# A change to a kernel

A Trainium2 kernel in Tile. Each change is traced through the code before it is run; then its result is given, and at the end why.

## The inputs

From the reference program:

~~~python
D_MODEL = 1024
BATCH = 1
SEQ = 256
DEPTH = 1
M_HEADS = 4
M_HEAD_DIM = D_MODEL // (2 * M_HEADS)
M_CHUNK = 64
CONV_W = 4
A_HEADS = 8
A_KV_GROUPS = 2
A_HPG = A_HEADS // A_KV_GROUPS
A_HEAD_DIM = D_MODEL // (2 * A_HEADS)
CMP_BLOCK = 32
CMP_STRIDE = 16
SEL_BLOCK = 64
SEL_TOP_N = 16
WINDOW = 512
Q_BLOCK = 128
FORCED_BONUS = 1e3
NUM_BUCKETS = 32
MAX_DISTANCE = 128
N_EXPERTS = 32
TOP_K = 4
D_EXPERT = D_MODEL
SWIGLU_LIMIT = 7.0
SWIGLU_ALPHA = 1.702
EXPERT_ROWS = 128
EPS = 1e-6
D_MIX = M_HEADS * M_HEAD_DIM + A_HEADS * A_HEAD_DIM
SPLIT_SIZES = (
    M_HEADS * M_HEAD_DIM,
    M_HEADS * M_HEAD_DIM,
    M_HEADS * M_HEAD_DIM,
    M_HEADS * M_HEAD_DIM,
    M_HEADS,
    M_HEADS,
    A_HEADS * A_HEAD_DIM,
    A_KV_GROUPS * A_HEAD_DIM,
    A_KV_GROUPS * A_HEAD_DIM,
    A_KV_GROUPS * A_HEAD_DIM,
    A_KV_GROUPS * A_HEAD_DIM,
    A_KV_GROUPS * A_HEAD_DIM,
    A_KV_GROUPS * A_HEAD_DIM,
    A_HEADS * 3,
)
D_IN = sum(SPLIT_SIZES)
IDX_DIM = 64
def setup_inputs(seed=0):
    out = dict(first_inputs(seed))
    for name, value in second_inputs(seed + 1).items():
        if name != "x":
            out[name + "_2"] = value
    return out
def setup_inputs(seed=0):
    import zlib
    import numpy as np
    out = dict(_drawn_inputs(seed))
    spreads = {}
    factors = {'g_post_ffn': 4.075,
     'pos_cmp_k': 200.0,
     'b_router': 4.311,
     'b_up': 8.0,
     'b_down': 8.0,
     'ada_b_2': 8.0,
     'q_norm_g_2': 8.0,
     'k_norm_g_2': 8.0,
     'idx_k_ln_g_2': 83.279,
     'idx_k_ln_b_2': 200.0,
     'conv_b_2': 8.0,
     'd_skip_2': 5.772,
     'ssm_norm_g_2': 3.676,
     'a_log_2': 29.384}
    for name, (base, spread) in spreads.items():
        noise = np.random.default_rng([zlib.crc32(name.encode()), seed]).standard_normal(out[name].shape)
        drawn = base * np.exp(spread * noise) if base else spread * noise
        out[name] = jnp.asarray(drawn.astype(out[name].dtype))
    for name, factor in factors.items():
        out[name] = (out[name] * factor).astype(out[name].dtype)
    return out
~~~

## The kernel

This version passes the check below. Parts that the changes do not touch are left out, as marked.

~~~python
import numpy as np
from collections import deque
from contextlib import ExitStack
import concourse.bass as bass
import concourse.tile as tile
from concourse import mybir
F32 = mybir.dt.float32
F32R = mybir.dt.float32r
BF = mybir.dt.bfloat16
I32 = mybir.dt.int32
U32 = mybir.dt.uint32
AF = mybir.ActivationFunctionType
OP = mybir.AluOpType
AX = mybir.AxisListType
PSUM = bass.MemoryType.PSUM
DRAM = bass.MemoryType.DRAM
ET = mybir.EngineType
EPS = 1e-6
S, D = 256, 1024
# ... lines 20 to 126 left out
NE = 32
class Stream:
    def __init__(self, nc, loads):
        self.nc, self.loads = nc, loads
        self.free, self.tiles, self.next, self.until = deque(), {}, 0, {}
# ... lines 132 to 135 left out
    def pump(self):
        while self.free and self.next < len(self.loads):
# ... lines 138 to 140 left out
            a, b, src = self.loads[self.next]
# ... lines 142 to 146 left out
    def get(self, n):
        return self.tiles[n][0]
    def done(self, n):
        self.free.append(self.tiles.pop(n)[1])
        self.pump()
class Flow:
    def __init__(self, nc, spl, psum, queues, pe, engines, ahead=3):
        self.nc, self.spl, self.psum, self.ahead = nc, spl, psum, ahead
        self.queues = {n: deque() for n in queues}
        self.rest, self.done, self.pend, self.owners = {}, set(), [], []
        self.pe, self.engines, self.bias = pe, engines, 0.0
# ... lines 158 to 179 left out
        for _ in range(n):
# ... lines 181 to 187 left out
    def halves(self, parts, after=None):
# ... lines 189 to 194 left out
        def first():
# ... lines 196 to 206 left out
        return first, second, lambda: self.wait(L[1]) or [H, L[0]]
# ... lines 208 to 227 left out
        while any(p is not None for p in self.pend):
# ... lines 229 to 231 left out
    def early(self, blocks, n, bias=0.0):
# ... lines 233 to 237 left out
        ws = [next(blocks) for _ in range(n)]
# ... lines 239 to 248 left out
    def group(self, name, n, products, then, blocks, before=None):
# ... lines 250 to 254 left out
        for j, (parts, after) in enumerate(blocks):
# ... lines 256 to 266 left out
def block_loads(w, c0, c1, ka, kn=8):
    v = w.rearrange("(k p) c -> p k c", p=128)
    return [(ka, c1 - c0, v[:, k:k + ka, c0:c1]) for k in range(0, kn, ka)]
def build(tc, A, out):
    nc = tc.nc
    ACT, SP = nc.scalar, nc.sync
    PE = Load(nc.tensor, PE_PRICES)
    V, G = (Load(e, p, lambda: PE.t) for e, p in ((nc.vector, DVE_PRICES), (nc.gpsimd, POOL_PRICES)))
    top = ExitStack()
    top.enter_context(tc.manual_schedule())
    con = top.enter_context(tc.tile_pool(name="con", bufs=1))
# ... lines 278 to 284 left out
    loads, at = [], {}
    def plan(name, ls):
        at[name] = range(len(loads), len(loads) + len(ls))
# ... lines 288 to 304 left out
        at[n] = []
# ... lines 306 to 336 left out
    ws = Stream(nc, loads)
# ... lines 338 to 359 left out
    def par(n):
        return cut(n, (PK, PK0, pk) if n in PK else (PK1, 0, [None, part.get("pk1")]))
# ... lines 362 to 366 left out
    ident = cs("ident")
# ... lines 368 to 372 left out
        for _ in range(3):
# ... lines 374 to 399 left out
        e.tensor_tensor(s_, s_, z, op=OP.mult)
# ... lines 401 to 411 left out
    modc = con.tile([128, 48], F32, name="modc")
    mod2c = con.tile([128, 24], F32, name="mod2c")
    sc = con.tile([128, 16], F32, name="sc")
    def silu_c(pool):
        th = pool.tile([128, 16], F32, name="th_c")
# ... lines 417 to 419 left out
        V.tensor_scalar(sc, th, 0.5, None, op0=OP.mult)
# ... lines 421 to 441 left out
    def row_of(out, col, tiles, back=None):
        for j0 in range(0, 8, 4):
            t = yield from tiles(f"prow{j0}")
            for j in range(4):
                PE.transpose(t[:, 128 * j:128 * j + 128], col[:, j0 + j:j0 + j + 1].to_broadcast([128, 128]), ident)
            yield
            ev(out[:, 128 * j0:128 * j0 + 512], t)
            if back:
                back(f"prow{j0}")
    def at_once(f):
        def g(name):
            return f(name)
            yield
        return g
# ... lines 456 to 496 left out
    def convolve(t, free, dst, sb, pre, cw, cb):
        th = sb.tile([128, 2, 256], F32, name="cth", tag="cth")
# ... lines 499 to 524 left out
    def cols(src, sb):
        y = sb.tile([128, 2, 256], F32R, name="yk", tag="cy", bufs=2)
        def first():
# ... lines 528 to 533 left out
    def block2(ss=None):
        bk = ExitStack()
        sb = bk.enter_context(tc.tile_pool(name="b2", bufs=1))
        spl = bk.enter_context(tc.tile_pool(name="spl2", bufs=1))
        ps = bk.enter_context(tc.tile_pool(name="p2", bufs=2, space=PSUM))
# ... lines 539 to 543 left out
        V.t = G.t = PE.t = 0.0
        lane, done, until = fl.lane, fl.done, fl.until
# ... lines 546 to 554 left out
        first = fl.early(blocks("idx", 4, par("w_dt").rearrange("p (k c) -> p k c", k=8)), 3, 9.0)
# ... lines 556 to 560 left out
        rp = T("posf", [128, 2])
# ... lines 562 to 706 left out
        def head_norm(t, h0, n, g):
            s2 = T("hn", [128, 2, n], bufs=2, tag=f"hn{n}")
            jk = [T("hjk", [128, 512], bufs=2) for _ in range(2)]
# ... lines 710 to 819 left out
        def cb_lane():
            for q in range(4):
                p = PB("pcb")
                PE.matmul(p[:, 0:256], bcT[:, q, 0:128], bcT[:, 4 + q], start=True, stop=True)
                PE.matmul(p[:, 256:384], bcT[:, q, 128:256], bcT[:, 4 + q, 128:256], start=True, stop=True,
                          skip_group_check=True)
# ... lines 826 to 851 left out
        def ssm_lane():
# ... lines 853 to 855 left out
            for c in range(16 + 2):
                if c < 16:
# ... lines 858 to 861 left out
                    for j in range(2):
                        PE.matmul(t1[:, 256:512], slr, ahl[:, 0, j, 2 * c:2 * c + 2, None].to_broadcast([128, 2, 128]),
                                  start=j == 0, stop=False, skip_group_check=True)
                        PE.matmul(t1[:, 256:512], onr, vc[:, 1, j].rearrange("p h l -> p (h l)"), start=False, stop=j == 1,
                                  skip_group_check=True)
# ... lines 867 to 874 left out
                if 0 < c < 17:
                    e = E.pop(c - 1)
                    t = Y[c - 1] = PB("pys")
                    for k in range(2):
                        h = 2 * (c - 1) + k
                        o = t[64 * k:64 * k + 64]
                        PE.matmul(o[:, 0:256], xc[:, 0, 64 * h:64 * h + 64], e[:, 0:2, k], start=True, stop=False,
                                  skip_group_check=True)
                        PE.matmul(o[:, 128:256], xc[:, 1, 64 * h:64 * h + 64], e[:, 2, k], start=False, stop=True,
                                  skip_group_check=True)
# ... lines 885 to 899 left out
        def za_lane(g):
            def f(t, free):
                while "cb" not in done:
                    yield
                th = [scratch(), scratch()]
# ... lines 905 to 942 left out
        def zs_lane(g):
            def f(t, free):
# ... lines 945 to 948 left out
                th = [zsl[0][:, 2 * g + c] for c in range(2)]
# ... lines 950 to 991 left out
        def branch(name, src, n, ready, after=None):
            i0, m = at[name][0], len(at[name])
            t, yks = [], []
            def mm(k, m_, w):
# ... lines 996 to 1000 left out
                for c in range(4):
                    cc = 4 * m_ + c
                    for n_, (wi, hi) in enumerate(PASS):
                        PE.matmul(t[cc // 2][:, 256 * (cc % 2):256 * (cc % 2) + 256], w[wi][:, 128 * c:128 * c + 128],
                                  yk[hi], start=k == 0 and n_ == 0 and cc % 2 == 0, stop=k == n - 1 and n_ == 2,
                                  skip_group_check=True)
                if after and k == n - 1 and m_ == 1:
                    after(t)
            for k in range(n):
                raw = ws.get(i0 + k // 2)
                ready(k)
                yk = cols(src[:, k], sb)
                for m_ in range(2):
                    w = fl.halves([raw[:, k % 2, 512 * m_:512 * m_ + 512]],
                                  (lambda k=k: ws.done(i0 + k // 2)) if k % 2 and m_ else None)
# ... lines 1016 to 1023 left out
        gg = T("gg3", [128, D], tag="cbm")
        lane("a", row_of(gg, mod2c[:, 16:24], at_once(PA)))
# ... lines 1026 to 1030 left out
        i0 = at["wo2"][0]
        def merge(k):
# ... lines 1033 to 1035 left out
            ACT.copy(yk[0][:, k], u)
        def mm(k, m_, w):
            if k == 0:
                to.append([(PB if m_ else PA)("pout") for i in range(2)])
            for i in range(2):
                for n_, (wi, hi) in enumerate(PASS):
                    PE.matmul(to[m_][i], yk[hi][:, k, 128 * i:128 * i + 128], w[wi], start=k == 0 and n_ == 0,
                              stop=k == 7 and n_ == 2)
            if k == 7:
                sl = slice(512 * m_, 512 * m_ + 512)
                for i in range(2):
# ... lines 1047 to 1049 left out
                    SP.dma_start(ov_[:, i, sl], xt[:, i, sl])
        for b in range(16):
            m_, k = divmod(b, 8)
            j = i0 + b // 4
            w = fl.halves([ws.get(j)[:, b % 4]], (lambda j=j: ws.done(j)) if b % 4 == 3 else None)
            fl.step(w, lambda w, k=k, m_=m_: mm(k, m_, w))
            for a in {1: (0, 1), 8: ()}.get(b, (b,)) if 0 < b < 9 else ():
# ... lines 1057 to 1063 left out
    ar = big.enter_context(tc.tile_pool(name="ar", bufs=1))
    AR = lambda j, name, shape, dt=F32: ar.tile(shape, dt, name=name, tag=f"s{j}")
    LAST = at["idx"][0]
    give = lambda *js: ws.add(ar, [f"s{j}" for j in js], LAST)
# ... lines 1068 to 1071 left out
    sb = b1.enter_context(tc.tile_pool(name="b1", bufs=1))
    spl = b1.enter_context(tc.tile_pool(name="spl", bufs=1))
    ps = b1.enter_context(tc.tile_pool(name="p1", bufs=1, space=PSUM))
    PG = lambda name: ps.tile([128, 512], F32, name=name, tag="g", bufs=4)
    PA = lambda name: ps.tile([128, 512], F32, name=name, tag="a", bufs=2)
    PY = lambda name: ps.tile([128, 512], F32, name=name, tag="y")
    PB = lambda name: ps.tile([128, 512], F32, name=name, tag="b")
    b0 = ExitStack()
    se = b0.enter_context(tc.tile_pool(name="b0", bufs=1, side="right"))
    TL = lambda name, shape, dt=F32, bufs=1, tag=None: sb.tile(shape, dt, name=name, tag=tag or name, bufs=bufs)
    T = lambda name, shape, dt=F32, bufs=1, tag=None: se.tile(shape, dt, name=name, tag=tag or name, bufs=bufs)
    ws.add(wA, WA)
    give(10)
    fl = Flow(nc, spl, ps, "abcdef", PE, (V, G))
    lane, done, until = fl.lane, fl.done, fl.until
# ... lines 1087 to 1090 left out
    ACT.dma_start(oh, A["cst1"][:32, OH:OH + 384])
    ACT.dma_start(relb, A["rel_bias"])
    silu_c(sb)
    wc = AR(5, "wc", [128, 2, 16, 64])
    kz = AR(7, "pcT", [128, 8, 256])
    pcT = kz
    G.memset(pcT, 0.0)
    xn = AR(2, "xn", [128, 2, D])
# ... lines 1099 to 1101 left out
    norm_rows(xn, xt, ss, sb)
# ... lines 1103 to 1106 left out
    def bu_lane():
        bu, bh = AR(8, "bu", [128, 1024]), AR(9, "bh", [128, 3, 512], BF)
        for q in range(4):
            SP.dma_start(bu[32 * q:32 * q + 32, 0:512], A["b_up"][:, 512 * q:512 * q + 512])
        for _ in range(4):
            yield
        for j in range(3):
            V.tensor_copy(e96[32 * j:32 * j + 32], ident[:32, :32])
# ... lines 1115 to 1118 left out
            if j < 2:
                ACT.copy(bu[:, 512:1024], bh[:, j])
# ... lines 1121 to 1125 left out
        V.tensor_reduce(sel, ident.rearrange("p (g e) -> p e g", g=4), axis=AX.X, op=OP.add)
    t = PY("pmod")
    xT = AR(9, "xTn", [128, 8, 256])
# ... lines 1129 to 1133 left out
    ACT.copy(w8[:, :256], tb[:8, :256])
    d8 = dr.tile([8, 384], F32, name="d8")
    ACT.dma_start(d8, w8)
    for j in range(8):
        mod_part(t, f"ada0{j}", j, 0, 4, j == 0, j == 7)
        if 1 < j < 6:
            for k in (2 * j - 4, 2 * j - 3):
                ev(xT[:, k], xk(k))
    t2 = PB("pmodT")
    m = mod_rows(t, sb)
    mod_T(m, t2)
    mod_out(t2, modc[:, 0:16], par("b_ada")[:, 0:16], 4)
    a1 = T("a1", [128, 8])
    V.scalar_tensor_tensor(a1, modc[:, 8:16], 1.0, par("g_pre_mix"), op0=OP.add, op1=OP.mult)
    hs = [AR(3 + j, f"h{j}", [128, 8, 256], F32R) for j in range(2)]
    first = fl.early(blocks("qa", 4), 3)
    hk = h_halves(hs, lambda k: xT[:, k], a1, modc[:, 0:8], lambda: T("hf", [128, 256], bufs=2))
    bias = AR(0, "bias", [128, 8, 256])
    trev = AR(6, "trev", [128, 8, 256])
    def bias_lane():
        ACT.dma_start(part["cst1"], A["cst1"][:, :OH])
        yield
        ACT.dma_start(part["pk1"], A["pk1"])
# ... lines 1157 to 1159 left out
        for _ in range(3):
            yield
        yield from load_rest()
        ACT.dma_start(wc.rearrange("p a b c -> p (a b c)"), A["w_cmp"])
        for _ in range(BL):
# ... lines 1165 to 1171 left out
    kz = AR(1, "kz", [128, 2, 2, 2, 256])
# ... lines 1173 to 1188 left out
    def qa_lane(t, free):
        qo["qa"] = AR(2, "qo", [128, 2, 1024])
# ... lines 1191 to 1194 left out
    def kv_blocks():
        for j, (p, after) in enumerate(blocks("kva", 2)):
# ... lines 1197 to 1204 left out
    def kv_lane(t, free):
        for br in range(2):
            src = t[1][:, 256 * br:256 * br + 256]
            for g in range(2):
                for o in range(2):
                    (ACT.copy if o else V.tensor_copy)(kz[64 * o:64 * o + 64, br, o, g], src[64 * g:64 * g + 64])
# ... lines 1211 to 1216 left out
        V.tensor_scalar(gate, gate, 0.5, 0.5, op0=OP.mult, op1=OP.add)
        for i, n in enumerate(("pos_k", "pos_v")):
            for g in range(2):
                for b in range(2):
                    base = t[0][64 * g:64 * g + 64, 256 * i + b:256 * i + b + 1]
                    v = bass.AP(tensor=base.tensor, offset=base.offset, ap=[list(base.ap[0]), [2, 16], [16, 15]])
                    V.tensor_tensor(xcmp[i][64 * b:64 * b + 64, :, g], v,
                                    par(n)[64 * b:64 * b + 64, :, None].to_broadcast([64, 16, 15]), op=OP.add)
# ... lines 1225 to 1227 left out
    def cmp_lane():
# ... lines 1229 to 1233 left out
        for l in range(16):
            PE.matmul(t[:30, 64:128], xcmp[1][:, l].rearrange("p g i -> p (g i)"), wc[:, 1, l], start=l == 0, stop=l == 15,
                      skip_group_check=True)
# ... lines 1237 to 1244 left out
        for i in range(2):
            for c in range(4):
                PE.matmul(tt[i][:, 2 * c:2 * c + 2, :N[i]], qo["q"][:, c, 128 * i:128 * i + 128],
                          kcz[:, :, 15 * (c // 2):15 * (c // 2) + N[i]], start=i == 0 and c == 0, stop=True,
                          skip_group_check=True)
# ... lines 1250 to 1275 left out
        for i in R:
            for h0 in (0, 4):
                t = PB("pcT")
                for h in range(4):
                    PE.transpose(t[:30, 128 * h:128 * h + 128], sc_[i][:, h0 + h], ident)
# ... lines 1281 to 1284 left out
    def att_lane():
        units = [(h, br) for h in range(8) for br in range(2)]
        n = len(units)
        P, M, S, W, X = {}, {}, {}, {}, {}
        ty = None
        qaT = qo["q"]
        for k in range(n + 3):
            u = k - 3
            if 0 <= u:
                h, br = units[u]
                if h % 2 == 0 and br == 0:
                    ty = PY("py")
# ... lines 1297 to 1299 left out
                PE.matmul(o[:, 0:256], vtok[:, br, 0, 64 * g:64 * g + 64], pT[:, 0:256], start=br == 0, stop=False,
                          skip_group_check=True)
                PE.matmul(o[:, 128:256], vtok[:, br, 1, 64 * g:64 * g + 64], pT[:, 256:384], start=False, stop=False,
                          skip_group_check=True)
            if 0 <= k - 2 < n:
                t = W[k - 2] = PA("pPT")
                p = P.pop(k - 2)
                for j in range(3):
                    PE.transpose(t[:, 128 * j:128 * j + 128], p[:, 128 * j:128 * j + 128], ident)
            if k < n:
# ... lines 1310 to 1312 left out
                PE.matmul(t[:, 128:384], qaT[:, h // 2, 128:256], kz[:, br, h % 2, h // 4, :], start=True, stop=True,
                          skip_group_check=True)
            if 0 <= k - 1 < n:
                m = M[k - 1]
                for i, (a, b) in enumerate(((0, 128), (128, 384))):
                    ACT.activation(P[k - 1][:, a:b], P[k - 1][:, a:b], AF.Exp, bias=m[:, i:i + 1], accum_out=m[:, 2 + i:3 + i])
            if 0 <= u and units[u][0] % 2 and units[u][1]:
# ... lines 1320 to 1322 left out
                for hh in (h - 1, h):
                    PE.matmul(ty[64 * (hh % 2):64 * (hh % 2) + 64, 0:256], vcm, pcT[:, hh], start=False, stop=True,
                              skip_group_check=True)
# ... lines 1326 to 1336 left out
            if 0 <= k - 1 < n:
# ... lines 1338 to 1340 left out
                for i, (a, b) in enumerate(((0, 128), (128, 384))):
# ... lines 1342 to 1344 left out
            if 0 <= k - 2 < n:
                x = X[k - 2] = T("pT", [128, 384], bufs=2)
                ACT.copy(x, W.pop(k - 2)[:, :384])
# ... lines 1348 to 1352 left out
    def put_y(c, v):
        if yc[0] is None:
            yc[:] = [AR(8 + j, f"yc{j}", [128, 8, 256], F32R) for j in range(2)]
        n = v.shape[-1]
        o = 0
        ACT.copy(yc[0][:, c, o:o + n], v)
        V.tensor_tensor(yc[1][:, c, o:o + n], v, yc[0][:, c, o:o + n], op=OP.subtract)
        done.add(("y", c))
    qk = AR(6, "qk", [128, 8, 256])
    cw = par("conv_qk").rearrange("p (j c) -> p j c", j=4)
# ... lines 1363 to 1373 left out
        G.tensor_scalar(og, og, 0.5, 0.5, op0=OP.mult, op1=OP.add)
# ... lines 1375 to 1378 left out
    def if_products(t, w, j):
        for k in range(8):
            for n, (wi, hi) in enumerate(PASS):
                PE.matmul(t[0][:64, :256], w[wi][:, 64 * k:64 * k + 64], hs[hi][:, k], start=k == 0 and n == 0,
                          stop=k == 7 and n == 2)
    def if_lane(t, free):
        while "pcT" not in done:
            yield
        gr = AR(5, "gr", [4, 8, 256])
        bif = par("b_if")
        ig, fx, u, z, z2, s_, cum, am = (gr[:, i] for i in range(8))
# ... lines 1390 to 1397 left out
        V.tensor_scalar(z, u, 2.0, None, op0=OP.add)
        V.reciprocal(z, z)
        G.tensor_tensor(z, z, u, op=OP.mult)
        yield from log1p_from(s_, z, z2, G)
        G.tensor_scalar(fx, fx, 0.0, None, op0=OP.min)
        yield
        G.tensor_scalar(s_, s_, -2.0, None, op0=OP.mult)
        G.tensor_tensor(fx, s_, fx, op=OP.add)
# ... lines 1406 to 1410 left out
        V.tensor_tensor(am, ig, cum, op=OP.subtract)
        V.tensor_tensor_scan(ig, am, z, -3.0e38, OP.max, OP.add)
        V.tensor_tensor(cum, cum, ig, op=OP.add)
        yield
        t = PB("pam")
        for j, src in enumerate((am, cum)):
            for i in range(2):
                PE.transpose(t[:, (2 * j + i) * 4:(2 * j + i) * 4 + 4], src[:, 128 * i:128 * i + 128], ident[:4, :4])
# ... lines 1419 to 1422 left out
    def mlstm_lane():
# ... lines 1424 to 1427 left out
        for hp in range(2):
            tb = PB("pRb")
            for j in range(2):
                h = 2 * hp + j
                PE.matmul(tb[:, 256 * j:256 * j + 256], ident[0:4, h:h + 1].to_broadcast([4, 128]), ig, start=j == 0, stop=True,
                          skip_group_check=True)
# ... lines 1434 to 1445 left out
            for j in range(2):
# ... lines 1447 to 1449 left out
                PE.matmul(tq[:, 256:384], qk[:, 4 + h, 128:256], qk[:, h, 128:256], start=True, stop=True, skip_group_check=True)
# ... lines 1451 to 1458 left out
                PE.matmul(nm[:, 1], w[:, j, 128:256], vext[:, 0, h], start=True, stop=False, skip_group_check=True)
                PE.matmul(nm[:, 1], w[:, j, 256:384], vext[:, 1, h], start=False, stop=True, skip_group_check=True)
# ... lines 1461 to 1471 left out
        ws.add(wB, [f"b{j}" for j in range(NB)], LAST)
# ... lines 1473 to 1476 left out
        for h in range(4):
            yield
            t = PB("pymT")
            for i in range(2):
                PE.transpose(t[:, 128 * i:128 * i + 128], ym[:, i, 128 * h:128 * h + 128], ident)
            yield
            put_y(h, t[:, :256])
        fin["t"] = AR(6, "fin", [128, 1536])
        yield from row_of(fin["t"][:, 0:1024], ggc, at_once(PB))
    ggc = TL("ggc", [128, 8])
    a2 = con.tile([128, 8], F32, name="a2")
    b2 = modc[:, 24:32]
    wr = par("w_router").rearrange("p (k e) -> p k e", k=8)
# ... lines 1490 to 1492 left out
    def ada_lane(owner, js, t):
        k = MODS[js[0]][:-1]
        if js[0] in (0, 8, 12, 16):
            mrow[k] = mod_rows(t, sb)
# ... lines 1497 to 1504 left out
        out, bias, lo = {"ada1": (modc[:, 16:32], "b_ada", 16), "ada2": (modc[:, 32:40], "b_ada", 32),
                         "ada3": (modc[:, 40:48], "b_ada", 40), "mod1": (mod2c[:, 16:24], "ada_b2", 16)}[k]
        w = out.shape[1]
        mod_out(t2, out, par(bias)[:, lo:lo + w], w // 4)
        done.add(("g", k))
        if k == "ada1":
            V.tensor_tensor(ggc, modc[:, 16:24], par("g_post_mix"), op=OP.mult)
        if k == "ada2":
            V.scalar_tensor_tensor(a2, modc[:, 32:40], 1.0, par("g_pre_ffn"), op0=OP.add, op1=OP.mult)
            V.tensor_tensor(wra, wr, a2[:, :, None].to_broadcast([128, 8, 32]), op=OP.mult)
    def ada(n):
        js = range(*ADA[n])
        t = []
        def one(j):
# ... lines 1519 to 1521 left out
            first, last = j == js[0], j == js[-1]
            mod_part(t[0], MODS[j], m, si, 4 if j < 8 else 2, first, last)
# ... lines 1524 to 1528 left out
    def along(n, before=None):
        steps = ada(n)
        def f(j):
            if j - 1 in AFTER[n]:
                next(steps)
            if before:
                before(j)
        return f, steps
    lane("a", bias_lane())
    def group(n, kind, q, f, before=None):
        b, steps = along(n, before)
        fl.group(n, 2, kind, (q, f), first if n == "qa" else blocks(n, 4), b)
        for _ in steps:
            pass
    group("qa", feat(hs), "b", qa_lane, hk)
    fl.group("kva", 4, kv_products, ("b", kv_lane), kv_blocks())
    for _ in ada("kva"):
        pass
    fl.group("if", 1, if_products, ("c", if_lane), [([par("w_if")], None)])
# ... lines 1548 to 1556 left out
    def wo(k, m_, first, last, w):
        if first:
            until(lambda: not fl.queues["e"])
            t.extend(fl.tiles("wout", 4))
        for i in range(2):
            for n, (wi, hi) in enumerate(PASS):
# ... lines 1563 to 1565 left out
    for j in WO:
        raw = ws.get(at[f"wout{j}"][0])
        for a in range(2):
            k = 2 * j + a
            for m_ in range(2):
                end = (lambda j=j: ws.done(at[f"wout{j}"][0])) if a and m_ else None
# ... lines 1572 to 1581 left out
    xq = AR(2, "xq", [128, 2, D])
# ... lines 1583 to 1590 left out
    tm = PY("pmod")
# ... lines 1592 to 1599 left out
    x2T = AR(1, "x2T", [128, 8, 256])
    for i in R:
        for k0 in (0, 4):
            tp = PA("px2T")
            for k in range(4):
                PE.transpose(tp[:, 128 * k:128 * k + 128], xt[:, i, 128 * (k0 + k):128 * (k0 + k) + 128], ident)
            (ACT.copy if k0 else V.tensor_copy)(x2T[:, k0:k0 + 4, 128 * i:128 * i + 128],
# ... lines 1607 to 1611 left out
    for k in range(8):
        o = 32 * (k % 4)
        PE.matmul(tl[o:o + 32, 0:256], wra[:, k], x2T[:, k], start=k < 4, stop=k >= 4, skip_group_check=True)
    late = AR(7, "late", [128, 1760])
    lp = late[:, 0:256]
    ACT.copy(lp, tl[:, 0:256])
    tl = PA("plog2")
    for i in R:
        PE.matmul(tl[:, 32 * i:32 * i + 32], lp[:, 128 * i:128 * i + 128], sel, start=i == 0, stop=True, skip_group_check=True)
# ... lines 1621 to 1623 left out
    counts = con.tile([1, 32], I32, name="counts")
    cmax, cmf = con.tile([1, 1], I32, name="cmax"), con.tile([1, 1], F32, name="cmf")
# ... lines 1626 to 1643 left out
    PE.matmul(tp[:, 32:64], ones16, member[:, 0], start=True, stop=False, skip_group_check=True)
    PE.matmul(tp[:, 32:64], us16, member[:, 1], start=False, stop=True, skip_group_check=True)
    tc_ = PA("pcnt")
    acc(tc_[:1, 0:32], [(ones16[:, 0:1], member[:, i]) for i in R])
    xn = xq
    xh = [AR(8 + i, f"xh{i}", [128, 2, D], F32R) for i in R]
    for i in R:
        ACT.activation(xh[0][:, i], xt[:, i], AF.Copy, scale=r2[:, i:i + 1])
        V.tensor_scalar(xn[:, i], xt[:, i], r2[:, i:i + 1], None, op0=OP.mult)
    V.scalar_tensor_tensor(pos, tp[:, 0:64].rearrange("p (i e) -> p i e", i=2), 1.0, member, op0=OP.add, op1=OP.mult)
    V.tensor_scalar(pos, pos, -1.0, None, op0=OP.add)
    V.tensor_copy(counts, tc_[:1, 0:32])
    V.tensor_reduce(cmf, tc_[:1, 0:32], axis=AX.X, op=OP.max)
    V.tensor_copy(cmax, cmf)
    for e, c in ((V, slice(0, 512)), (G, slice(512, 1024))):
        e.tensor_tensor(xh[1][:, :, c], xn[:, :, c], xh[0][:, :, c], op=OP.subtract)
    mod0(M0[1], 8)
    bd, gT = late[:32, 0:D], late[:32, D:D + 256]
    ACT.dma_start(bd, A["b_down"])
    mrow = mod_rows(tm, sb)
    t2 = PB("pmodT")
    mod_T(mrow, t2)
    mod_out(t2, mod2c[:, 0:16], par("ada_b2")[:, 0:16], 4)
    b1.close()
    mo = ExitStack()
# ... lines 1669 to 1681 stand in the diff
            V.tensor_tensor(S_[:, i], iota[:, None, 0:64].to_broadcast([128, n, 64]),
                            pos[:, i, e0:e0 + n, None].to_broadcast([128, n, 64]), op=OP.is_equal)
        for k0 in range(0, 8, 2):
            t = PM("pga")
            for k in range(2):
                for j, (h, i) in enumerate(((0, 0), (1, 0), (0, 1), (1, 1))):
                    PE.matmul(t[:, 256 * k:256 * k + 64 * n], xh[h][:, i, 128 * (k0 + k):128 * (k0 + k) + 128],
                              S_[:, i].rearrange("p e s -> p (e s)"), start=k == 0 and j == 0, stop=j == 3,
                              skip_group_check=True)
            for k in range(2):
                src = t[:, 256 * k:256 * k + 64 * n].rearrange("p (e s) -> p e s", e=n)
                c = slice(k0 + k, k0 + k + 1)
                if k:
                    ACT.activation(x[:, :n, k0 + k], src, AF.Identity, bias=b2[:, c], scale=a2[:, c])
                else:
                    V.tensor_scalar(x[:, :n, k0 + k], src, a2[:, c], b2[:, c], op0=OP.mult, op1=OP.add)
            yield
    def gates_lane():
        pr, sm = sb.tile([128, 2, 4], F32, name="pr"), sb.tile([128, 2, 2], F32, name="sm")
        V.tensor_scalar(sm[:, :, 0:1], mx[:, :, 0:1], -1.0, None, op0=OP.mult)
        for i in range(2):
            ACT.activation(pr[:, i], mx[:, i, 0:4], AF.Exp, bias=sm[:, i, 0:1], accum_out=sm[:, i, 1:2])
        V.reciprocal(sm[:, :, 1:2], sm[:, :, 1:2])
        V.tensor_tensor(pr, pr, sm[:, :, 1:2].to_broadcast([128, 2, 4]), op=OP.mult)
        V.tensor_tensor(hit, hit, pr[:, :, :, None].to_broadcast(wide), op=OP.mult)
        V.tensor_reduce(gates, hit.rearrange("p i j e -> p i e j"), axis=AX.X, op=OP.add)
        V.tensor_scalar(ghalf, gates, 0.5, None, op0=OP.mult)
        yield
        tg = PM("pgT")
        for i in range(2):
            PE.transpose(tg[:32, 128 * i:128 * i + 128], gates[:, i], ident)
        ACT.copy(gT, tg[:32, :256])
        yield
        for i in range(2):
            for n in range(2):
                PE.matmul(yacc[i][n], gT[:, 128 * i:128 * i + 128], bd[:, 512 * n:512 * n + 512], start=True, stop=False,
                          skip_group_check=True)
        yield
    def up_bias(e, U):
        for q in range(4):
            PE.matmul(U[32 * q:32 * q + 32], e96[:, e:e + 1].to_broadcast([96, 32]),
                      bu3.rearrange("p (b c) -> p b c", b=2)[:, :, 256 * q:256 * q + 256], start=True, stop=False,
                      skip_group_check=True)
    def up_k(U, x, k, wt):
        for q in range(4):
            PE.matmul(U[32 * q:32 * q + 32], x, wt.rearrange("p a (b c) -> p (a b) c", b=2)[:, :, 256 * q:256 * q + 256],
                      start=False, stop=k == 7, skip_group_check=True)
    def swiglu(U, act, lc, th):
        V.tensor_scalar(act, U[:, 0:256], 7.0, None, op0=OP.min)
        V.tensor_scalar(lc, U[:, 256:512], -7.0, 7.0, op0=OP.max, op1=OP.min)
# ... lines 1732 to 1769 stand in the diff
                o = slice(64 * n, 64 * n + 64)
                PE.matmul(yacc[i][n], g[o, 128 * i:128 * i + 128], y[o], start=False, stop=False, skip_group_check=True)
    ov = AR(1, "ov", [128, 8, 256])
    def gather_chunk(e, b):
        So = sb.tile([128, 2, 32], F32R, name="So", tag="So")
        x = sb.tile([128, 8, 32], F32, name="xo", tag="xo")
        for i in range(2):
            V.tensor_scalar(So[:, i], iota[:, 32 * b:32 * b + 32], pos[:, i, e:e + 1], None, op0=OP.is_equal)
        t = PM("pgo")
        for k in range(8):
            for j, (h, i) in enumerate(((0, 0), (1, 0), (0, 1), (1, 1))):
                PE.matmul(t[:, 32 * k:32 * k + 32], xh[h][:, i, 128 * k:128 * k + 128], So[:, i],
                          start=k == 0 and j == 0, stop=j == 3, skip_group_check=True)
        for k in range(8):
            src, c = t[:, 32 * k:32 * k + 32], slice(k, k + 1)
            if k % 2:
                ACT.activation(x[:, k], src, AF.Identity, bias=b2[:, c], scale=a2[:, c])
# ... lines 1787 to 1897 stand in the diff
            sl = slice(512 * n, 512 * n + 512)
            ACT.activation(jk[:, 0:512], yacc[i][n], AF.Square, accum_out=sq[:, 2 * i + n:2 * i + n + 1])
            V.tensor_tensor(yg[:, i, sl], yacc[i][n], gg2[:, sl], op=OP.mult)
    V.tensor_reduce(ss, sq.rearrange("p (i m) -> p i m", m=2), axis=AX.X, op=OP.add)
    rstd(rs, ss)
    q = yg[:, 1, 512:1024]
    ACT.activation(q, q, AF.Copy, scale=rs[:, 1:2])
    G.tensor_tensor(xt[:, 1, 512:1024], q, xt[:, 1, 512:1024], op=OP.add)
    for i, w in ((0, D), (1, 512)):
        V.scalar_tensor_tensor(xt[:, i, :w], yg[:, i, :w], rs[:, i:i + 1], xt[:, i, :w], op0=OP.mult, op1=OP.add)
        ACT.activation(jk, xt[:, i], AF.Square, accum_out=s3[:, i:i + 1])
    mo.close()
    bx.close()
    big.close()
    block2(s3)
    top.close()
_OUT = ((1, 256, 1024), "float32")
def kernel(**inputs):
    import concourse.bacc as bacc
    from concourse.bass_utils import run_bass_kernel_spmd as run
    nc = bacc.Bacc("TRN2", target_bir_lowering=False, num_devices=1)
    arrays, aps = {}, {}
    for name, a in prep(inputs).items():
        arrays[f"in_{name}"] = a
        aps[name] = nc.dram_tensor(f"in_{name}", a.shape, mybir.dt.from_np(a.dtype), kind="ExternalInput").ap()
# ... lines 1923 to 1927 left out
~~~

## The check

Each version is built for the chip and then run in the instruction-level simulator with its race detector on. The run must end, and the outputs must be finite and agree with the reference within bounds. A version can fail by a data race, a semaphore race, a deadlock, NaN or inf, wrong values, a read of memory that it has not written, or a refusal by the build. The simulator fills memory that was never written with NaN and refuses most reads of bytes that still belong to an earlier tile. Tile gives a tile its slot at its first write; tiles of one tag take their slots in the order in which the code first writes them, while other ready work may be reordered; a deadlock over slots is found when the kernel is built.

## Change 1, to the kernel above

~~~diff
--- before.py
+++ after.py
@@ -1669,13 +1669,10 @@
     sb = mo.enter_context(tc.tile_pool(name="mo", bufs=1))
     pa = mo.enter_context(tc.tile_pool(name="pa", bufs=1, space=PSUM))
     ps = mo.enter_context(tc.tile_pool(name="pm", bufs=2, space=PSUM))
-    PU = lambda name: ps.tile([128, 512], F32, name=name, tag="u", bufs=1)
-    PM = lambda name: ps.tile([128, 512], F32, name=name, tag="m")
-    PO = lambda name: ps.tile([128, 512], F32, name=name, tag="o", bufs=1)
+    PU, PO, PY, PM = (lambda name, tag=tag: ps.tile([128, 512], F32, name=name, tag=tag, bufs=1) for tag in "uoym")
     yacc = [[pa.tile([128, 512], F32, name=f"yacc{i}{n}") for n in range(2)] for i in range(2)]
     give(6, 2)
     iota = cs("iota")
-    rv = {}
     def gather(x, e0, n):
         S_ = sb.tile([128, 2, n, 64], F32R, name="S", tag="S")
         for i in range(2):
@@ -1732,38 +1729,32 @@
         ACT.activation(th, act, AF.Tanh, scale=0.5 * 1.702)
         V.scalar_tensor_tensor(act, th, 1.0, act, op0=OP.add, op1=OP.mult)
         V.scalar_tensor_tensor(act, lc, 1.0, act, op0=OP.add, op1=OP.mult)
-    def act_T(act, dst):
-        t = PM("paT")
-        for c in range(2):
-            PE.transpose(t[:, 128 * c:128 * c + 128], act[:, 128 * c:128 * c + 128], ident)
-        ACT.copy(dst, t[:, :256].rearrange("p (c s) -> p c s", c=2))
-    def slots(e, s0, tag, bufs=1):
+    def gate_slots(e, s0, tag):
         gt = sb.tile([128, 2, 128], F32, name="gt", tag="gt" + tag)
         for i in range(2):
             V.tensor_scalar(gt[:, i].rearrange("p (r w) -> p r w", r=4), iota[:, None, s0:s0 + 32].to_broadcast([128, 4, 32]),
                             pos[:, i, e:e + 1], ghalf[:, i, e:e + 1], op0=OP.is_equal, op1=OP.mult)
-        yield
-        t = PM("pG")
+        return gt
+    def turn(act, gt, a, g):
+        t = PM("paT")
+        for c in range(2):
+            PE.transpose(t[:, 128 * c:128 * c + 128], act[:, 128 * c:128 * c + 128], ident)
         for i in range(2):
-            PE.transpose(t[:, 128 * i:128 * i + 128], gt[:, i], ident)
-        g = sb.tile([128, 256], F32, name=tag, tag=tag, bufs=bufs)
-        V.tensor_copy(g, t[:, :256])
-        yield g
-    def down(aT, wd):
-        t = PM("pY")
-        for k in range(8):
-            h, c = divmod(k, 2)
-            for q in range(4):
-                PE.matmul(t[32 * q:32 * q + 32, 0:256], aT[:, c, 32 * h:32 * h + 32],
-                          wd[k // 2][:, k % 2, 256 * q:256 * q + 256], start=k == 0, stop=k == 7, skip_group_check=True)
-        return t
+            PE.transpose(t[:, 256 + 128 * i:384 + 128 * i], gt[:, i], ident)
+        ACT.copy(a, t[:, :256].rearrange("p (c s) -> p c s", c=2))
+        V.tensor_copy(g, t[:, 256:512])
+    def down_k(t, aT, k, wt, first=True):
+        h, c = divmod(k, 2)
+        for q in range(4):
+            PE.matmul(t[32 * q:32 * q + 32], aT[:, c, 32 * h:32 * h + 32], wt[:, k % 2, 256 * q:256 * q + 256],
+                      start=first and k == 0, stop=k == 7, skip_group_check=True)
     yz = [sb.tile([128, 512], F32, name=f"yz{j}") for j in range(3)]
     for y in yz:
         G.memset(y, 0.0)
     def y_out(t, y):
         for q in range(4):
             o, c = 32 * q, 256 * (q % 2)
-            (ACT.copy if q % 2 else V.tensor_copy)(y[o:o + 32, c:c + 256], t[o:o + 32, 0:256])
+            (ACT.copy if q % 2 else V.tensor_copy)(y[o:o + 32, c:c + 256], t[o:o + 32])
     def scatter(g, y):
         for i in range(2):
             for n in range(2):
@@ -1787,111 +1778,132 @@
             else:
                 V.tensor_scalar(x[:, k], src, a2[:, c], b2[:, c], op0=OP.mult, op1=OP.add)
         return x
-    def chunk_up(e, x, wu, act):
-        U = PO("pUo")
-        up_bias(e, U)
-        for k in range(8):
-            up_k(U, x(k), k, wu(k))
-        lc, th = (sb.tile([128, 256], F32, name=n, tag=n) for n in ("lco", "tho"))
-        swiglu(U, act, lc, th)
-    def chunk_down(e, b, act, wd):
-        gl_ = slots(e, 32 * b, "Go")
-        next(gl_)
-        a = sb.tile([128, 2, 128], F32, name="aTo", tag="aTo")
-        act_T(act, a)
-        g = next(gl_)
-        y_out(down(a, wd), yz[2])
-        scatter(g, yz[2])
-    def over_up(e, wu, xT):
-        with tc.If(rv[e] > 32):
-            chunk_up(e, lambda k: xT[:, e % 4, k, 32:64], wu, ov[:, 2 * (e % 2)])
-            with tc.If(rv[e] > 64):
-                x = gather_chunk(e, 2)
-                chunk_up(e, lambda k: x[:, k], wu, ov[:, 2 * (e % 2) + 1])
-    def over_down(e, wd):
-        with tc.If(rv[e] > 32):
-            chunk_down(e, 1, ov[:, 2 * (e % 2)], wd)
-            with tc.If(rv[e] > 64):
-                chunk_down(e, 2, ov[:, 2 * (e % 2) + 1], wd)
+    tmp = lambda n, shape=(128, 256): sb.tile(list(shape), F32, name=n, tag=n)
     def far(e, r, b=3):
         with tc.If(r > 32 * b):
             x = gather_chunk(e, b)
-            def weights(src, k):
-                t = AR(3 + k % 2, "wf", [128, 2048])
+            def weights(src):
+                t = AR(7, "wf", [128, 2048])
                 v = t.rearrange("p (a b) -> p a b", a=src[0])
                 SP.dma_start(v, src[2])
                 return v
-            lu, ld = block_loads(A["w_up"][e], 0, 2048, 1), block_loads(A["w_down"][e], 0, 1024, 2)
-            chunk_up(e, lambda k: x[:, k], lambda k: weights(lu[k], k), ov[:, 4])
-            wf = {}
-            class Late:
-                def __getitem__(self, k):
-                    if k not in wf:
-                        wf[k] = weights(ld[k], k)
-                    return wf[k]
-            chunk_down(e, b, ov[:, 4], Late())
+            U, act, a, g = PO("pUo"), ov[:, 4], tmp("aTo", (128, 2, 128)), tmp("Go")
+            up_bias(e, U)
+            for k, src in enumerate(block_loads(A["w_up"][e], 0, 2048, 1)):
+                up_k(U, x[:, k], k, weights(src))
+            swiglu(U, act, tmp("lco"), tmp("tho"))
+            turn(act, gate_slots(e, 32 * b, "Go"), a, g)
+            t = PY("pY")[:, 0:256]
+            for j, src in enumerate(block_loads(A["w_down"][e], 0, 1024, 2)):
+                w = weights(src)
+                for k in (2 * j, 2 * j + 1):
+                    down_k(t, a, k, w)
+            y_out(t, yz[2])
+            scatter(g, yz[2])
             if b < 7:
                 far(e, r, b + 1)
-    aT = {}
+    three = (ET.PE, ET.Activation, ET.DVE)
+    rv, rp = {}, {}
+    def counted(e):
+        rv[e], rp[e] = (nc.values_load(counts[0:1, e:e + 1], engines=g, min_val=0, max_val=256) for g in (three, three[:1]))
+    xo = {}
+    def third(e):
+        with tc.If(rv[e] > 64):
+            xo[e] = gather_chunk(e, 2)
+    aT, gT_ = {}, {}
     gl = gates_lane()
+    counted(0)
+    third(0)
+    steps = iter(())
     for e in range(NE + 1):
+        p = e - 1
+        if e == 0:
+            xT = AR(0, "xT", [128, 4, 8, 64])
+            steps = gather(xT, 0, 4)
+            next(steps)
+        if e == NE - 1:
+            many = three + (ET.SP,)
+            with tc.If(nc.values_load(cmax[0:1, 0:1], engines=many, min_val=0, max_val=256) > 96):
+                for o in range(NE):
+                    far(o, nc.values_load(counts[0:1, o:o + 1], engines=many, min_val=0, max_val=256))
+            gg2, ggc = AR(7, "gg2", [128, D]), sb.tile([128, 8], F32, name="ggc2")
+            V.tensor_tensor(ggc, modc[:, 40:48], par("g_post_ffn"), op=OP.mult)
+            for _ in row_of(gg2, ggc, at_once(PM)):
+                pass
         if e < NE:
             i0 = at[f"up{e}"][0]
-            steps = iter(())
-            if e % 4 == 0:
-                xT = AR(0, "xT", [128, 4, 8, 64])
-                steps = gather(xT, e, min(4, NE - e))
-                next(steps)
-            U = PU("pU")
+            U, Uo, Ux = PU("pU"), PO("pUo"), PM("pUx") if e else PY("pUx")
             up_bias(e, U)
             act, lc, th = (sb.tile([128, 256], F32, name=n, tag=n, bufs=b) for n, b in (("act", 2), ("lc", 1), ("th", 1)))
-            if e:
-                gs = slots(e - 1, 0, "G", 2)
-                next(gs)
-            wu = lambda k: ws.get(i0 + k)
             for k in range(8):
-                if k % 2 == 0:
+                if e == 0 and k % 2 == 0:
                     next(steps, None)
-                up_k(U, xT[:, e % 4, k, 0:32], k, wu(k))
+                w = ws.get(i0 + k)
+                up_k(U, xT[:, e % 4, k, 0:32], k, w)
+                with tc.If(rp[e] > 32):
+                    if k == 0:
+                        up_bias(e, Uo)
+                    up_k(Uo, xT[:, e % 4, k, 32:64], k, w)
+                    with tc.If(rp[e] > 64):
+                        if k == 0:
+                            up_bias(e, Ux)
+                        up_k(Ux, xo[e][:, k], k, w)
+                ws.done(i0 + k)
                 if e == 0 and k < 3:
                     next(gl)
-                if e and k == 2:
-                    g = next(gs)
-                if k == 3:
-                    rv[e] = nc.values_load(counts[0:1, e:e + 1], engines=(ET.PE, ET.Activation, ET.DVE), min_val=0, max_val=256)
+                if k == 3 and e < NE - 1:
+                    counted(e + 1)
+            gt = gate_slots(e, 0, "G")
             swiglu(U, act, lc, th)
-            over_up(e, wu, xT)
-            for j in range(8):
-                ws.done(i0 + j)
+            o1, o2 = (ov[:, 2 * (e % 2) + j] for j in range(2))
+            with tc.If(rv[e] > 32):
+                swiglu(Uo, o1, tmp("lco"), tmp("tho"))
+                with tc.If(rv[e] > 64):
+                    swiglu(Ux, o2, tmp("lco"), tmp("tho"))
+        if e < NE - 1 and e % 4 == 3:
+            xT = AR(0, "xT", [128, 4, 8, 64])
+            steps = gather(xT, e + 1, 4)
         if e:
-            d0 = at[f"down{e - 1}"][0]
-            wd = [ws.get(d0 + k) for k in range(4)]
-            if e == NE:
-                gs = slots(e - 1, 0, "G", 2)
-                next(gs)
-                g = next(gs)
-                gg2, ggc = AR(0, "gg2", [128, D]), sb.tile([128, 8], F32, name="ggc2")
-                V.tensor_tensor(ggc, modc[:, 40:48], par("g_post_ffn"), op=OP.mult)
-                for _ in row_of(gg2, ggc, at_once(PM)):
-                    pass
-                over_down(e - 1, wd)
-            y_out(down(aT[e - 1], wd), yz[e % 2])
+            d0 = at[f"down{p}"][0]
+            wd = [ws.get(d0 + j) for j in range(4)]
+            t = PY("pY")
+            for j in range(4):
+                for k in (2 * j, 2 * j + 1):
+                    down_k(t[:, 0:256], aT[p], k, wd[j])
+                with tc.If(rp[p] > 32):
+                    for k in (2 * j, 2 * j + 1):
+                        down_k(t[:, 256:512], aTo, k, wd[j], False)
+                next(steps, None)
+            y_out(t[:, 0:256], yz[e % 2])
+        for _ in steps:
+            pass
         if e < NE:
-            aT[e] = sb.tile([128, 2, 128], F32, name="aT", tag="aT", bufs=2)
-            act_T(act, aT[e])
+            aT[e], gT_[e] = (sb.tile(s_, F32, name=n, tag=n, bufs=2) for n, s_ in (("aT", [128, 2, 128]), ("G", [128, 256])))
+            turn(act, gt, aT[e], gT_[e])
         if e:
-            scatter(g, yz[e % 2])
-            if e < NE:
-                over_down(e - 1, wd)
-            for k in range(4):
-                ws.done(d0 + k)
-    many = (ET.PE, ET.Activation, ET.DVE, ET.SP)
-    with tc.If(nc.values_load(cmax[0:1, 0:1], engines=many, min_val=0, max_val=256) > 96):
-        for e in range(NE):
-            far(e, nc.values_load(counts[0:1, e:e + 1], engines=many, min_val=0, max_val=256))
+            scatter(gT_[p], yz[e % 2])
+            with tc.If(rv[p] > 32):
+                y_out(t[:, 256:512], yz[2])
+                scatter(go, yz[2])
+                with tc.If(rv[p] > 64):
+                    t = PM("pYx")[:, 0:256]
+                    for k in range(8):
+                        down_k(t, ov[:, 5].rearrange("p (c s) -> p c s", c=2), k, wd[k // 2])
+                    y_out(t, yz[2])
+                    scatter(ov[:, 6], yz[2])
+            for j in range(4):
+                ws.done(d0 + j)
+        if e < NE:
+            with tc.If(rv[e] > 32):
+                aTo, go = tmp("aTo", (128, 2, 128)), tmp("Go")
+                turn(o1, gate_slots(e, 32, "Go"), aTo, go)
+                with tc.If(rv[e] > 64):
+                    turn(o2, gate_slots(e, 64, "Go"), ov[:, 5].rearrange("p (c s) -> p c s", c=2), ov[:, 6])
+            if e < NE - 1:
+                third(e + 1)
     sq, ss, rs = (sb.tile([128, n], F32, name=f"{m}3") for m, n in (("sq", 4), ("ss", 2), ("rs", 2)))
     yg = AR(8, "yg", [128, 2, D])
-    jk = AR(7, "jk", [128, D])
+    jk = AR(0, "jk", [128, D])
     s3 = con.tile([128, 2], F32, name="ss4")
     for n in (1, 0):
         for i in range(2):
~~~

### Trace

**Step 1. The hunks in order.**
- Pool lambdas: `PU, PO, PY, PM` become tags u, o, y, m of pool `pm`, each `bufs=1`. Tag m drops from the pool's 2 to 1, and tag y is new.
- `act_T` and `slots` become `gate_slots` (tag `"gt" + tag`) and `turn` (one m bank, columns 0:256 and 256:512). `down` becomes `down_k`, with a `first` flag.
- `chunk_up`, `chunk_down`, `over_up` and `over_down` go. `far` uses SBUF tags `xo`, `So`, `aTo`, `Go`, `gtGo`, `lco`, `tho`, slot s7 for weights, and PSUM m, o, y.
- `third(e)` gathers slots 64:96 of an expert ahead of its use, into `xo[e]`.
- In the loop, overflow matmuls sit inside the up and down passes; `aTo, go` pass from one trip to the next; `far` moves from after the loop to the head of trip `e == NE - 1`.
- The tail: `gg2` goes to s7 and `jk` to s0.

**Step 2. PSUM space.** `yacc` takes 4 banks and u, o, y, m take one each, which is 8 of 8. The total fits exactly.

**Step 3. Do `down_k`'s two groups in one bank destroy each other?** The bank `t = PY("pY")` holds columns 0:256 for the main chunk and 256:512 for the overflow. For j = 0 the main group runs k = 0 with `start=True` on each quadrant q, which clears that quadrant's bits over the whole 2 KiB bank. Overflow comes after with `first=False`, so its start is never set. The Trainium skill's PSUM page says a matmul without `first_mm` overwrites where the bit is clear, so overflow k = 0 overwrites columns 256:512 and later k add. Main k = 1 does not clear again. The columns are disjoint, so the sums hold.

**Step 4. First trip.** `gather(xT, 0, 4)` yields after k0 = 0, 2, 4, 6. One `next` runs before the loop, then one each at k = 0, 2, 4 before the `up_k` that needs k = 2, 4, 6, so every slice of `xT` is written before it is read. `gl` is advanced at k = 0, 1, 2: `ghalf` is computed in the first advance and the `yacc` bias with `start=True` is issued in the third. `gate_slots(0, 0, "G")` follows the k loop, so `ghalf` exists. Tag m is used here by pga and pgT, so `PY("pUx")` takes y; no down pass runs at e = 0. Its swiglu read lies before the `PY("pY")` of e = 1, so y is free by then.

**Step 5. A middle trip, e = 3, on tag m.** Order of first writes: pUx, read by `swiglu(Ux, o2, ...)`; the four pga of the next gather; paT of `turn(act, ...)`; pYx, read by `y_out`; paT for o1 and for o2; pgo of `third(4)`. Each is finished by its readers before the next begins. The new `xT` in s0 follows the last `up_k` of e = 3. For `aT` and `G`, with 2 buffers, trip 3 writes the second copy while trip 2's copy is read by down and scatter, and trip 1's copy was read last in trip 2. These fit.

**Step 6. Weights.** `ws.done(i0 + k)` now comes after both up matmuls on w, including the conditional ones. Down tiles are kept until after the pYx block. This order is consistent.

**Step 7. Which one-slot tiles are live across a trip boundary?** Three are:
- `xo[e + 1]`: `third(e + 1)` writes it at the end of trip e, and `up_k(Ux, xo[e][:, k], k, w)` reads it in the next trip. Tag `xo`, pool `mo`, `bufs=1`.
- `aTo`: written by `turn(o1, ...)` at the end of trip e and read by `down_k(t[:, 256:512], aTo, k, wd[j], False)` in the next trip. `tmp` passes no bufs, so one slot.
- `go`: tag `Go`, one slot, read by `scatter(go, yz[2])` in the next trip.

For ordinary trips the next write of each tag comes after those reads: aTo of trip e is written below trip e's down loop, and `third(e + 1)` below trip e's up loop. These close.

**Step 8. Does `far` at the head of trip 31 respect that?** At the end of trip 30, `third(31)` writes `xo[31]`, and `turn` writes expert 30's `aTo` and `go`. Their reads are all in the body of trip 31. The head of trip 31 then runs `far(o, ...)` for o = 0..31. Inside, `x = gather_chunk(e, b)` makes a new tile of tag `xo`, and `a, g = tmp("aTo", ...), tmp("Go")` make new tiles of the other two tags. The If is a runtime branch, but its instructions and tiles are traced whatever the counts are.

**Step 9. Follow `xo`.** The first write of far's x (`ACT.activation(x[:, k], ...)` or the V form) needs the slot of `xo[31]`. That slot is released only when every accessor is done, among them `up_k(Ux, xo[31][:, k], ...)`, written later.

Could that read be moved ahead? It writes `Ux = PM("pUx")`, tag m with one slot, and first writes of tag m keep code order. Far's pgo is first written earlier than pUx, so pUx needs pgo released, and pgo is released only when the reads that write x are done. Hence x waits for `xo[31]`, which waits for `up_k(Ux)`, which waits for pgo, which waits for x. The cycle closes for any reordering. `tc.manual_schedule()` at the top of `build` leaves even less room.

**Step 10. Follow `aTo`.** Far's `turn` must write a new `aTo`, which needs expert 30's released by the trip 31 `down_k`. That writes `t = PY("pY")`, tag y with one slot, whose first write comes after far's own pY; far's pY is written by `down_k(t, a, ...)`, which reads the new `aTo`. This is a second cycle. `Go` repeats the pattern through `scatter(go, yz[2])`.

**Step 11. Did the former version have this?** There the far loop stood after the whole expert loop, and overflow tiles such as `aTo` were made and consumed inside one `chunk_down`. Nothing of tags xo, aTo or Go was live at that point, so the crossing is new.

**Step 12. Remaining places.** `gg2` in s7 follows `wf` and the `late` reads of e = 0. `jk` in s0 follows the last `xT` reads in trip 31. In `turn`, four transposes fill one bank and both copies read after them. Operands of PE, ACT and V are SBUF or PSUM in legal forms. The If on `rp` holds only PE instructions and its register is loaded for PE.

**Step 13. Weighing.** The arithmetic and the PSUM bits appear sound. The slot cycles of steps 9 and 10 depend on no data and hold on every schedule. The forecast is that building should stop on a slot deadlock around `far`, before any value is computed.

Verdict before the run: it deadlocks (chance of passing: 6 in 100).

### Result

The version deadlocked.

~~~text
DeadlockException: Deadlock detected!
Tile xo_15444 (needed by I-15428, BassTileConditionalBlock from kernel.py::1826) is waiting for a slot of tag 'xo' (without tag= or offset=, a tile's tag is its name) of pool 'mo' (bufs=1); all of that tag's slots are held by xo_15371.
If the tiles on a line above must be live at the same time, raise bufs= for their tag or give some of them another tag.
  line 1936, in kernel: with tile.TileContext(nc) as tc:
~~~

## Trying a fix

Step 9 found it: `xo_15444`, which the conditional block needs, is the `x` of `far`, and `xo_15371` holds the one slot of 'xo' for the reads in trip 31. Step 10's `aTo` and `Go` are the same slip. `ov[:, 0]` to `ov[:, 2]` are idle there.

~~~diff
--- before.py
+++ after.py
@@ -1762,7 +1762,6 @@
                 PE.matmul(yacc[i][n], g[o, 128 * i:128 * i + 128], y[o], start=False, stop=False, skip_group_check=True)
     ov = AR(1, "ov", [128, 8, 256])
-    def gather_chunk(e, b):
+    def gather_chunk(e, b, x):
         So = sb.tile([128, 2, 32], F32R, name="So", tag="So")
-        x = sb.tile([128, 8, 32], F32, name="xo", tag="xo")
         for i in range(2):
             V.tensor_scalar(So[:, i], iota[:, 32 * b:32 * b + 32], pos[:, i, e:e + 1], None, op0=OP.is_equal)
@@ -1782,5 +1781,5 @@
     def far(e, r, b=3):
         with tc.If(r > 32 * b):
-            x = gather_chunk(e, b)
+            x = gather_chunk(e, b, ov[:, 0].rearrange("p (k s) -> p k s", k=8))
             def weights(src):
                 t = AR(7, "wf", [128, 2048])
@@ -1788,5 +1787,5 @@
                 SP.dma_start(v, src[2])
                 return v
-            U, act, a, g = PO("pUo"), ov[:, 4], tmp("aTo", (128, 2, 128)), tmp("Go")
+            U, act, a, g = PO("pUo"), ov[:, 4], ov[:, 1].rearrange("p (c s) -> p c s", c=2), ov[:, 2]
             up_bias(e, U)
             for k, src in enumerate(block_loads(A["w_up"][e], 0, 2048, 1)):
@@ -1810,5 +1809,5 @@
     def third(e):
         with tc.If(rv[e] > 64):
-            xo[e] = gather_chunk(e, 2)
+            xo[e] = gather_chunk(e, 2, tmp("xo", (128, 8, 32)))
     aT, gT_ = {}, {}
     gl = gates_lane()
~~~

`far` then asks for no slot that a live tile holds. Trip 30's `turn` has read `ov[:, 0]` and `ov[:, 1]`, trip 29's has read `ov[:, 2]`, and trip 31 writes `ov[:, 2]` only after `far`. Each view has 256 columns, so no space is added. The remaining risk is in code that the deadlock hid: the body of trip 31, `gg2` in s7, and values across the conditional blocks. Chance of passing: 80 in 100.

The patched version passed the check.

The run confirms that the slot cycles are gone and that the code behind them builds; the patched version was not run on a chip. It cures the fault for the check: `far` keeps its place and works in `ov`, so the tiles waiting for trip 31 stay whole. One run took all three moves together, so none is proven alone, and no printed line shows whether a count above 96 ran `far`.

## Why change 1 failed

A one-slot tile keeps its slot until its last reader is done, and Tile schedules an `If` as one unit whatever the counts are. A block therefore cannot wait inside for a reader that is ordered after it, even when its branch would not be taken. The original kernel was protected because each tile of the tags `xo`, `aTo` and `Go` was made and used up inside one call.

On a chip. The build stops while the instructions are being ordered, so no program exists and nothing reaches a chip.

The trace in hindsight. The forecast was right, and step 9 decided it. Step 7's count of three is short: `xT` of slot s0, which has one slot and is made anew every four trips, also lives across trips; `far` makes no tile of s0, so the forecast does not rest on it. The recounts of step 2 (8 of 8 banks), step 5 (four pga) and step 8 (o = 0..31) agree. The failing run settles the `xo` cycle. The `aTo` and `Go` cycles of step 10 follow from the code but are not in the message; the patched version has neither, since `far` now uses views of `ov`. Step 6's "both" is loose: up to three `up_k` calls read one `w`, into `U`, `Uo` and `Ux`, and `ws.done(i0 + k)` stands after all of them. Step 6 and the s7 and s0 remarks of step 12 lean on left-out lines of `Stream` and of the slots' release. The patched version's pass fits them.

To carry over. When a change lets a tile live longer, for instance into the next loop trip, look for any code between its first write and its last read that makes a tile of the same tag, even under a rarely taken `tc.If`, and count whether the tag has slots for all the tiles live at once. If the answer is to share one tile, check that the block does not overwrite the live data.
